# A change to a kernel

A Trainium2 kernel in Tile. Each change is traced through the code before it is run; then its result is given, and at the end why.

## The inputs

From the reference program:

~~~python
D_MODEL = 1024
BATCH = 1
SEQ = 1024
DEPTH = 1
D_CONV = D_MODEL // 2
D_POOL = D_MODEL // 2
D_SC = D_MODEL // 2
CONV_A_K = 31
SC_K = 3
POOL_WINDOWS = (2, 4, 8, 16)
N_POOL_GROUPS = len(POOL_WINDOWS)
POOL_GROUP_DIM = D_POOL // N_POOL_GROUPS
POOL_OUT_DIM = D_MODEL // N_POOL_GROUPS
MAX_WINDOW = max(POOL_WINDOWS)
N_BRANCH = 3
PROJ_SPLITS = (D_CONV, 2 * D_CONV, 2 * D_CONV + D_POOL, 2 * D_CONV + D_POOL + D_SC,
               2 * D_CONV + D_POOL + 2 * D_SC, 2 * D_CONV + D_POOL + 3 * D_SC)
D_IN_PROJ = 2 * D_CONV + D_POOL + 3 * D_SC + N_BRANCH * D_MODEL
N_MEM = 256
XATTN_HEADS = 4
XATTN_HEAD_DIM = D_MODEL // XATTN_HEADS
MOE_GROUPS = 4
EXPERTS_PER_GROUP = 4
N_EXPERTS = MOE_GROUPS * EXPERTS_PER_GROUP
EXPERT_TOP_K = 2
D_EXPERT = D_MODEL // 4
EPS = 1e-6
kernel_name = "hybrid_gated_conv_pool_shortconv_hiermoe"
~~~

The reference program's inputs, by name, type and shape:

~~~text
x: float32 [1, 1024, 1024]
mem: float32 [1, 256, 1024]
norm_mix_g: float32 [1, 1024]
w_in: float32 [1, 1024, 6144]
conv_a_w: float32 [1, 31, 512]
conv_a_b: float32 [1, 512]
ln_a_g: float32 [1, 512]
ln_a_b: float32 [1, 512]
w_a_out: float32 [1, 512, 1024]
w_pool_grp: float32 [1, 4, 128, 256]
pool_scale: float32 [1, 1024]
conv_c_w: float32 [1, 3, 512]
w_c_out: float32 [1, 512, 1024]
w_o: float32 [1, 1024, 1024]
norm_x_g: float32 [1, 1024]
norm_mem_g: float32 [1, 1024]
w_xq: float32 [1, 1024, 1024]
w_xkv: float32 [1, 1024, 2048]
w_xo: float32 [1, 1024, 1024]
norm_ffn_g: float32 [1, 1024]
w_rg: float32 [1, 1024, 4]
b_rg: float32 [1, 4]
w_re: float32 [1, 1024, 16]
b_re: float32 [1, 16]
w_e_gate: float32 [1, 16, 1024, 256]
w_e_up: float32 [1, 16, 1024, 256]
w_e_down: float32 [1, 16, 256, 1024]
norm_f_g: float32 [1024]
~~~

## The kernel

This version passes the check below. Parts that the changes do not touch are left out, as marked.

~~~python
from contextlib import ExitStack
import concourse.bass as bass
import concourse.tile as tile
from concourse import mybir
from concourse.bass import ds
from concourse.masks import make_identity
from concourse._compat import with_exitstack
F32 = mybir.dt.float32
F32R = mybir.dt.float32r
BF16 = mybir.dt.bfloat16
I32 = mybir.dt.int32
AF = mybir.ActivationFunctionType
OP = mybir.AluOpType
# ... lines 14 to 16 left out
P = 128
H = P // 2
D = 1024
S = 1024
KD = D // P
NT = S // P
NMEM = 256
NH = 4
NE = 16
# ... lines 26 to 28 left out
EPS = 1e-6
BIG = 1e30
NBLK = S // P
ORDER = [0, 4, 8, 12, 1, 5, 9, 13, 2, 6, 10, 14, 3, 7, 11, 15]
NF = 13
NB_MORE = NF * (NBLK - 2) + (NE - NF) * NBLK
# ... lines 35 to 41 left out
class Split:
    def __init__(self, hi, lo):
        self.hi = hi
        self.lo = lo
    def __getitem__(self, i):
        return Split(self.hi[i], self.lo[i])
def mm3(nc, outs, lhs, rhs, first, last):
    for o, r in zip(outs, rhs):
        nc.tensor.matmul(o, lhsT=lhs.hi, rhs=r.hi, start=first, stop=False)
    for o, r in zip(outs, rhs):
        nc.tensor.matmul(o, lhsT=lhs.hi, rhs=r.lo, start=False, stop=False)
    for o, r in zip(outs, rhs):
        nc.tensor.matmul(o, lhsT=lhs.lo, rhs=r.hi, start=False, stop=last)
class Stream:
# ... lines 56 to 67 left out
    def load_to(self, n):
        n = min(n, len(self.items))
        while self.n_dma < n:
            i = self.n_dma
            src = self.items[i][0]
# ... lines 73 to 76 left out
            r = r[:, :src.shape[1]]
            self.queue.dma_start(r, src)
            self.raw[i] = r
            self.n_dma += 1
    def split_to(self, n):
# ... lines 82 to 84 left out
        while self.n_split < n:
            i = self.n_split
            pool, th, tl, nb = self.rings_of(i)
            hi = pool.tile([P, D], F32R, tag=th, bufs=nb, name=f"wh{i}")
            lo = pool.tile([P, D], F32R, tag=tl, bufs=nb, name=f"wl{i}")
            raw = self.raw.pop(i)
            w = raw.shape[1]
            hi = hi[:, :w]
            lo = lo[:, :w]
            g = self.items[i][1]
            if g is None:
                e_hi, e_lo = self.units_of(i)
                if e_hi is nc.scalar:
                    e_hi.copy(hi, raw)
                else:
                    e_hi.tensor_copy(hi, raw)
                e_lo.tensor_tensor(lo, raw, hi.bitcast(F32), op=OP.subtract)
            else:
                nc.scalar.activation(hi, raw, AF.Copy, scale=g)
                nc.vector.scalar_tensor_tensor(lo, raw, g, hi.bitcast(F32), op0=OP.mult, op1=OP.subtract)
            self.got[i] = Split(hi, lo)
# ... lines 106 to 110 left out
def kernel_body(ctx: ExitStack, tc: tile.TileContext, x, mem, rows, cols, w_in, w_ac,
# ... lines 112 to 114 left out
    pe, act, dve, pool_e = nc.tensor, nc.scalar, nc.vector, nc.gpsimd
    dram = ctx.enter_context(tc.tile_pool(name="dram", bufs=1, space=DRAM))
    kv_d = dram.tile([4, P, D], F32, name="kv_d")
    x1_d = dram.tile([S, D], F32, name="x1_d")
    t_d = dram.tile([S + P, D], F32, name="t_d")
    x2_d = dram.tile([S + 4 * P, D], F32, name="x2_d")
# ... lines 121 to 125 left out
    sm = psums.enter_context(tc.tile_pool(name="sm", bufs=2, space=PSUM))
    small = ctx.enter_context(tc.tile_pool(name="small", bufs=2))
# ... lines 128 to 137 left out
    ident2 = colt[:, 0:H]
# ... lines 139 to 141 left out
    def rstd_of(ss, name, n=1, y=None, base=EPS):
        pool = small if y is None else mo
        v = pool.tile([P, NT], F32, tag="v", bufs=2, name=f"v_{name}")[:, :n]
        if y is None:
            y = pool.tile([P, NT], F32, tag="y", bufs=2, name=f"y_{name}")[:, :n]
        pool_e.tensor_scalar(v, ss, 1.0 / D, base, op0=OP.mult, op1=OP.add)
        pool_e.tensor_tensor(y, v, minus_half[:, :n], op=OP.pow)
        return y
    def sumsq(src, junk, name):
        ss = small.tile([P, 1], F32, tag="ss", name=f"ss_{name}")
        act.activation(junk, src, AF.Square, accum_out=ss)
        return ss
    def transposes(src, name, n=8):
        ps = acc_tile(f"tr_{name}")
        for k in range(n):
            pe.transpose(ps[:, k * P:(k + 1) * P], src[:, k * P:(k + 1) * P], ident)
        return ps
    def split_into(dst, src):
        act.copy(dst.hi, src)
        dve.tensor_tensor(dst.lo, src, dst.hi.bitcast(F32), op=OP.subtract)
# ... lines 162 to 167 left out
    hT = Split(hpool.tile([P, KD, S], F32R, name="hTh"), hpool.tile([P, KD, S], F32R, name="hTl"))
# ... lines 169 to 174 left out
    def load_rows(key, src, queue):
        t = pp.tile([P, D], F32, tag="xr", bufs=5, name=f"xr_{key}")
        xr[key] = t
        queue.dma_start(t, src)
# ... lines 179 to 189 left out
    dve.memset(epst, EPS)
# ... lines 191 to 200 left out
    def prep_square(key, b, i, n):
        if i == 0:
            sums[b] = small.tile([P, n], F32, tag="ssb", name=f"ssb{b}")
        act.activation(junk, xr[key], AF.Square, accum_out=sums[b][:, i:i + 1])
    def prep_rstd(b, n):
        rstds[b] = rstd_of(sums[b], b, n)
# ... lines 207 to 219 left out
    for h in range(2):
        src = {4 * h + k: mps[h][:, k * NMEM:(k + 1) * NMEM] for k in range(4)}
        for k in src:
            act.activation(memT.hi[:, k, :], src[k], AF.Copy, scale=col("gm", k))
        if h == 0:
            st.split_to(1)
        for k in src:
            dve.scalar_tensor_tensor(memT.lo[:, k, :], src[k], col("gm", k), memT.hi[:, k, :].bitcast(F32),
                                     op0=OP.mult, op1=OP.subtract)
# ... lines 229 to 234 left out
    nc.sync.dma_start(g_mix, rows[0:1, :].to_broadcast([P, D]))
# ... lines 236 to 241 left out
        ps = sm.tile([P, 512], F32, tag="sm", name="rbm_ps")
# ... lines 243 to 296 left out
    for c in range(16):
# ... lines 298 to 304 left out
        if c == 0:
            for k in range(KD):
                pe.matmul(o, lhsT=w.hi[:, k * P:(k + 1) * P], rhs=memT.hi[:, k, :], start=k == 0, stop=False)
                pe.matmul(o, lhsT=w.hi[:, k * P:(k + 1) * P], rhs=memT.lo[:, k, :], start=False, stop=False)
            for k in range(KD):
                pe.matmul(o, lhsT=w.lo[:, k * P:(k + 1) * P], rhs=memT.hi[:, k, :], start=False, stop=k == KD - 1)
# ... lines 311 to 320 left out
        if c % 4 == 3:
            ev = pp.tile([P, D], F32, tag="ev", bufs=2, name=f"kvev{c}")
            dve.tensor_tensor(ev.rearrange("p (c m) -> p c m", c=4), ps.rearrange("p (c m) -> p c m", c=4),
                              rbm[:, None, :].to_broadcast([P, 4, NMEM]), op=OP.mult)
# ... lines 325 to 342 left out
    def fill(n):
        for _ in range(n):
            if fillers:
                fillers.pop(0)()
    conv = [ap_.tile([P, S], F32, name=f"conv{i}") for i in range(4)]
    def queue_conv(i, glu):
        def tap0():
            dve.tensor_scalar(conv[i], glu[:, 0:S], col("conv_w", i * TAPS), col("conv_b", i),
                              op0=OP.mult, op1=OP.add)
        fillers.append(tap0)
        for k in range(1, TAPS):
            fillers.append(lambda k=k: dve.scalar_tensor_tensor(
                conv[i], glu[:, k:k + S], col("conv_w", i * TAPS + k), conv[i], op0=OP.mult, op1=OP.add))
# ... lines 356 to 378 left out
    def stage_a(i):
        proj(("in", T_AG + i), ev_sig(("a", i)), 5)
        def ev(ps):
            glu = ap_.tile([P, PADA + S], F32, tag="glu", bufs=2, name=f"glu{i}")
            pool_e.memset(glu[:, 0:PADA], 0.0)
            dve.tensor_tensor(glu[:, PADA:PADA + S], ps, sig.pop(("a", i)), op=OP.mult)
            queue_conv(i, glu)
        proj(("in", T_AV + i), ev, 5)
    def stage_p(g):
        w = 2 << g
        bh = mp.tile([P, S], F32R, tag="bh", bufs=4, name=f"ph{g}")
        bl = mp.tile([P, S], F32R, tag="bl", bufs=4, name=f"pl{g}")
        pooled = Split(bh, bl)
        def ev_u(ps):
            u = tmp_tile(f"u{g}", D + PADP)
            pool_e.memset(u[:, 0:PADP], 0.0)
            act.copy(u[:, PADP:], ps)
            s = u
            lo = 0
            sh = 1
            while sh < w:
                nx = tmp_tile(f"s{g}_{sh}", D + PADP)
                dve.tensor_tensor(nx[:, lo + sh:], s[:, lo + sh:], s[:, lo:D + PADP - sh], op=OP.add)
                lo += sh
# ... lines 403 to 405 left out
            dve.scalar_tensor_tensor(r, s[:, PADP:], 1.0 / w, u[:, PADP:], op0=OP.mult, op1=OP.subtract)
            c0 = CW["cinv"] + g * 16
            dve.tensor_tensor(r[:, 0:16], s[:, PADP:PADP + 16], colt[:, c0:c0 + 16], op=OP.mult)
            dve.tensor_tensor(r[:, 0:16], r[:, 0:16], u[:, PADP:PADP + 16], op=OP.subtract)
# ... lines 410 to 425 left out
    def stage_c1(i):
        loc = {}
        def ev_x(ps):
            t = tmp_tile(f"cx{i}")
            act.copy(t, ps)
            loc["x"] = t
        def ev_c(ps):
            p = tmp_tile(f"cp{i}", 2 + S)
            pool_e.memset(p[:, 0:2], 0.0)
            dve.tensor_tensor(p[:, 2:2 + S], ps, loc["x"], op=OP.mult)
            c = tmp_tile(f"cc{i}")
            dve.tensor_scalar(c, p[:, 0:S], col("conv_c", 3 * i), None, op0=OP.mult)
            for k in (1, 2):
                dve.scalar_tensor_tensor(c, p[:, k:k + S], col("conv_c", 3 * i + k), c, op0=OP.mult, op1=OP.add)
            loc["c"] = c
        def ev_b(ps):
            c = loc["c"]
            dve.tensor_tensor(c, ps, c, op=OP.mult)
            b = Split(mp.tile([P, S], F32R, tag="bh", bufs=4, name=f"cbh{i}"),
                      mp.tile([P, S], F32R, tag="bl", bufs=4, name=f"cbl{i}"))
# ... lines 446 to 450 left out
    def stage_out(br, tg, j, bvec):
        proj(("in", tg + j), ev_sig((br, j)), 4)
        def mm():
            w = mst.get(W_ITEM[("out", br, j // 2)])
            ps = acc_tile(f"pso{br}_{j}")
# ... lines 456 to 459 left out
        def mm_halves():
            w = mst.get(W_ITEM[("out", br, j // 2)])
            pss = []
            for c0 in (0, 512):
                ps = sm.tile([P, 512], F32, tag="sm", name=f"pso{br}_{j}_{c0}")
# ... lines 465 to 485 left out
    def ln_queue():
# ... lines 487 to 499 left out
        def f_cen(i, h):
            sl = conv[i][:, h * 512:(h + 1) * 512]
            dve.tensor_tensor(sl, sl, loc["mean", h], op=OP.subtract)
        def f_sq(i):
            q = tmp_tile(f"lnsq{i}")
            act.activation(q, conv[i], AF.Square)
# ... lines 506 to 516 left out
        def f_newton(h):
# ... lines 518 to 522 left out
            for _ in range(2):
                dve.scalar_tensor_tensor(q, var, EPS, y, op0=OP.add, op1=OP.mult)
# ... lines 525 to 562 left out
    def split_s():
        fill(len(fillers))
        for i in range(4):
            b = Split(mp.tile([P, S], F32R, tag="bh", bufs=4, name=f"sh{i}"),
                      mp.tile([P, S], F32R, tag="bl", bufs=4, name=f"sl{i}"))
# ... lines 568 to 572 left out
    for n, (wi, mm, ev, nf) in enumerate(steps):
# ... lines 574 to 583 left out
        if n == 2:
            for dst in (t_d, out):
                nc.sync.dma_start(dst[S:S + P, :], zeros)
            for g in range(4):
                x2_rows.append(nc.sync.dma_start(x2_d[S + g * P:S + (g + 1) * P, :], zeros))
# ... lines 589 to 591 left out
        ps = mm()
# ... lines 593 to 595 left out
    rp = ctx.enter_context(tc.tile_pool(name="rp", bufs=1, reuse_waits="tile"))
# ... lines 597 to 600 left out
    pool_e.memset(atp.tile([P, 32], F32, name="shift"), 0.0)
# ... lines 602 to 619 left out
    def raw_of_ring(i):
# ... lines 621 to 623 left out
        return (ringp, "raw2", 4) if q < 7 else (mo, "raw3", N_RAW3)
# ... lines 625 to 659 left out
    cnti = rp.tile([P, NE + 4], I32, name="cnti")
    cntf = rp.tile([P, NE + 4], F32, name="cntf")
    res = {}
    def res_load(g, src):
        t = atp.tile([P, D], F32, tag="res", bufs=3, name=f"res{g}")
        nc.sync.dma_start(t, src[(g % NT) * P:(g % NT + 1) * P, :])
        res[g] = t
    def routing_loads():
        nc.sync.dma_start(grow, rows[1:2, :].to_broadcast([P, D]))
        nc.sync.dma_start(w_rt, w_r)
        nc.sync.dma_start(b_rt, b_r.to_broadcast([P, 20]))
        small_int = dict(allow_small_or_imprecise_dtypes=True)
        pool_e.iota(iota256, pattern=[[1, 256]], base=0, channel_multiplier=0, **small_int)
        pool_e.iota(desc, pattern=[[-1, NE]], base=NE, channel_multiplier=0, **small_int)
        pool_e.iota(tokp[:, 0, :], pattern=[[0, NT]], base=0, channel_multiplier=1, **small_int)
        pool_e.iota(tokp[:, 1, :], pattern=[[P, NT]], base=0, channel_multiplier=0, **small_int)
        pool_e.iota(idxf, pattern=[[0, 2], [0, NE]], base=S, channel_multiplier=1, **small_int)
        for k in range(2):
            pool_e.iota(tokr[:, k, :, 1:3], pattern=[[P, NT], [P, 2]], base=-S, channel_multiplier=0, **small_int)
        pool_e.iota(gcol, pattern=[[0, 2], [P, 4], [0, 4]], base=0, channel_multiplier=0, **small_int)
        pool_e.iota(trif, pattern=[[1, P]], base=0, channel_multiplier=-1, **small_int)
    def routing_consts():
# ... lines 682 to 684 left out
        dve.tensor_tensor(ident2, ident[:, 0:H], ident[:, H:P], op=OP.add)
# ... lines 686 to 690 left out
    def act_split(name):
        return Split(atp.tile([P, KD, P], F32R, tag="ah", bufs=2, name=f"ah{name}"),
                     atp.tile([P, KD, P], F32R, tag="al", bufs=2, name=f"al{name}"))
# ... lines 694 to 698 left out
        dve.tensor_tensor(r, ps, r, op=OP.add)
# ... lines 700 to 705 left out
    def w_norm(t):
        x1, xn, ss = live.pop(("x1", t))
        dve.tensor_scalar(xn, x1, rstd_of(ss, f"w{t}"), None, op0=OP.mult)
# ... lines 709 to 711 left out
    def tr_back(key, t):
        ps = transposes(live.pop((key, t)), f"{key}{t}")
        act.copy(slot(t), k8(ps))
    def post_s(ps, t):
# ... lines 716 to 721 left out
        for h in range(NH):
            sl = slice(h * NMEM, (h + 1) * NMEM)
            act.activation(pr[:, sl], ps[:, sl], AF.Exp, scale=sc, bias=mx[:, h:h + 1],
                           accum_out=sums[:, h:h + 1])
        live["e", t] = pr, sums
    def s_norm(t):
        pr, sums = live.pop(("e", t))
        dve.reciprocal(sums, sums)
        for h in range(NH):
            sl = slice(h * NMEM, (h + 1) * NMEM)
            dve.tensor_scalar(pr[:, sl], pr[:, sl], sums[:, h:h + 1], None, op0=OP.mult)
        live["s", t] = pr
    def post_v(ps, t):
        x2, xn, ss = post_norm(ps, 16 + t, x2_d, "v")
        r = rstd_of(ss, f"v{t}")
# ... lines 737 to 749 left out
    def v_tr(t):
        ps = transposes(res[16 + t], f"v{t}")
        tT = row_tile(f"tT{t}")
        act.copy(tT, ps)
# ... lines 754 to 761 left out
    def v_choice(t, pr):
# ... lines 763 to 767 left out
        dve.tensor_tensor(ml, lg[:, t, 4:20].rearrange("p (g e) -> p g e", g=4),
                          gsel[:, :, None].to_broadcast([P, 4, 4]), op=OP.add)
# ... lines 770 to 776 left out
    def v_rank(t):
# ... lines 778 to 784 left out
        for k, s in ((0, s1), (1, s2)):
            dve.scalar_tensor_tensor(junk, s[:, t, :], 1.0, prk[:, 0:NE], op0=OP.mult, op1=OP.mult,
                                     accum_out=r12[:, k, t:t + 1])
# ... lines 788 to 791 left out
        for k, s in ((0, s1), (1, s2)):
            si.append(sml.tile([P, 3, NE], BF16, tag=f"si{k}", name=f"si{k}_{t}"))
            dve.tensor_tensor(si[k], s[:, t:t + 1, :].to_broadcast([P, 3, NE]),
                              tokr[:, k, t, :, None].to_broadcast([P, 3, NE]), op=OP.mult)
# ... lines 796 to 816 left out
        ps = acc_tile(f"{name}{t}")
# ... lines 818 to 831 left out
        ps = gemm("w", t, w, mid)
# ... lines 833 to 842 left out
    for i in range(KD):
        wq = ast.get(I_WQ + i)
        ps = acc_tile(f"A{i}")
# ... lines 846 to 854 left out
        act.activation(a.hi, ps, AF.Copy, scale=col("gx", i))
        dve.scalar_tensor_tensor(a.lo, ps, col("gx", i), a.hi.bitcast(F32), op0=OP.mult, op1=OP.subtract)
# ... lines 857 to 864 left out
        ps = gemm("s", t, wa, mid)
# ... lines 866 to 883 left out
        ps = acc_tile(f"VW{j}")
# ... lines 885 to 907 left out
        ps = gemm("v", t, wv, mid)
# ... lines 909 to 920 left out
    ss = small.tile([P, 1], F32, tag="ss", name="ss_v7a")
    ss2 = small.tile([P, 1], F32, tag="ss", name="ss_v7b")
    ph = [acc_tile(f"v7_{h}")[:, 0:512] for h in range(2)]
    seven = {}
    def cols(h):
        return slice(h * 512, (h + 1) * 512)
    def add_half(h):
        dve.tensor_tensor(x2[:, cols(h)], ph[h], x2[:, cols(h)], op=OP.add)
        act.activation(xn[:, cols(h)], x2[:, cols(h)], AF.Square, accum_out=(ss, ss2)[h])
        (dve if h else pool_e).tensor_tensor(xgr[:, cols(h)], x2[:, cols(h)], grow[:, cols(h)], op=OP.mult)
    def tr_half(h):
# ... lines 932 to 935 left out
        act.copy(tT7[:, cols(h)], seven["tr"][:, cols(h)])
# ... lines 937 to 942 left out
                f()
    ast.load_to(EW + 2 * T7)
    add_half(1)
    x2_rows.append(nc.sync.dma_start(x2_d[T7 * P:, :][0:P, :], x2))
    pool_e.tensor_scalar(ss, ss, 1.0 / D, EPS, op0=OP.mult, op1=OP.add)
    rstd7 = rstd_of(ss2, "v7", base=ss)
    rt7 = sm.tile([P, 512], F32, tag="sm", name="rt7")
    logits(rt7, tT7, range(4))
    tr_half(1)
    v_slots(6)
    act.activation(xn, xgr, AF.Copy, scale=rstd7)
    act.dma_start(t_d[T7 * P:S, :], xn)
    logits(rt7, tT7, range(4, 8))
    live["v", T7] = rstd7
    v_choice(T7, rt7)
    v_rank(7)
    v_slots(7)
    ET = mybir.EngineType
    CALC = [ET.PE, ET.Activation, ET.DVE]
    CALC_P = CALC + [ET.Pool]
    pc = sm.tile([P, 512], F32, tag="sm", name="pc")
    pe.matmul(pc[:, 0:NE], lhsT=ones, rhs=msum, start=True, stop=True)
    SLOTS = {"y": (0, 1, 2)}
    mslots = {"y": 0}
    x_free, x_slot = [3, 4, 5, 6, 7], {}
    def mslot(kind):
        i = SLOTS[kind][mslots[kind] % len(SLOTS[kind])]
        mslots[kind] += 1
        return merged[:, i, :]
    xg = {}
    def tok_of_slot(e, b):
        return toki[:, b, ORDER[e]:ORDER[e] + 1]
    def w_of_slot(e, b):
        return wslot[:, b, ORDER[e]:ORDER[e] + 1]
    wtwice = gs.rearrange("p t g -> p (t g)")[:, 0:NE]
    def w_twice(e):
        return wtwice[:, ORDER[e]:ORDER[e] + 1]
    def count_of(e, engines):
        return nc.values_load(cnti[0:1, ORDER[e]:ORDER[e] + 1], engines=engines, min_val=0, max_val=S)
    def by_rows(e, b, move, n=None):
        idx = tok_of_slot(e, b)
        if b == 0 or n:
            n = n or P
            move(n, idx[0:n])
            return
        with tc.If(count_of(e, [ET.Pool]) > P + H) as cmp:
            move(P, idx)
        with cmp.Else():
            move(H, idx[0:H])
    def gather_rows(dst, src, e, b, n=None):
        by_rows(e, b, n=n, move=lambda n, idx: pool_e.indirect_dma_start(
            out=dst[0:n], out_offset=None, in_=src[:, :], in_offset=bass.IndirectOffsetOnAxis(ap=idx, axis=0)))
    x2_row = idxf.bitcast(I32)
    adds = []
    def in_order(i, g):
        tc.chain_iter_dep(f"x2_{g}", i.ins)
    def after(i, j):
        tc.add_manual_dep(i.ins, j.ins.name, mybir.DependencyInfo(mybir.DependencyClass.Sync, mybir.DependencyReason.DATA),
                          reason="rows of x2")
    def x2_mark():
        i = pool_e.memset(between, 0.0)
        for g in range(4):
            in_order(i, g)
        return i
    def add_rows(ys, e, b, n):
        pool_e.memset(between, 0.0)
        g = ORDER[e] // 4
        i = pool_e.indirect_dma_start(
            out=x2_d[:, :], out_offset=bass.IndirectOffsetOnAxis(ap=x2_row[0:n, b, ORDER[e]:ORDER[e] + 1], axis=0),
            in_=ys[0:n], in_offset=None, compute_op=OP.add)
        for j, gj in adds:
            if gj != g:
                tc.declare_no_dep(i.ins, j.ins, reason="different rows")
        in_order(i, g)
        adds.append((i, g))
    def gather(e, b):
        x_slot[e, b] = x_free.pop(0)
        xg[e, b] = merged[:, x_slot[e, b], :]
        gather_rows(xg[e, b], t_d, e, b)
    def gathered_used(e, b):
# ... lines 1023 to 1030 stand in the diff
            gather(e, 1)
    gather_second(0)
    gather(1, 0)
    gather_second(1)
    def x_tr(src, ps):
        for k in range(KD):
            pe.transpose(ps[k // 4][:, k % 4 * P:(k % 4 + 1) * P], src[:, k * P:(k + 1) * P], ident)
    def x_split(ps, dst):
        for h in range(2):
            split_into(dst[h], ps[h].rearrange("p (k c) -> p k c", k=4))
    def x_in(src, ps, dst):
        x_tr(src, ps)
        x_split(ps, dst)
    def gate_up(xs, w, ps):
        for h in range(2):
            for x, y in (("hi", "hi"), ("hi", "lo"), ("lo", "hi")):
                for k in range(4):
                    c0 = (k % 2) * 512
                    pe.matmul(ps, lhsT=getattr(xs[h], x)[:, k, :], rhs=getattr(w[2 * h + k // 2], y)[:, c0:c0 + 512],
                              start=(h, k, x, y) == (0, 0, "hi", "hi"), stop=(h, k, x) == (1, 3, "lo"))
        return ps
    wfull = xpool.tile([P, 2, NT, NE], F32, name="wfull")
    wpart = xpool.tile([P, 2, NT, 3, NE], BF16, name="wpart")
    gv = xpool.tile([P, NT], F32, name="gv")
    e4 = xpool.tile([P, NT, 4], F32, name="e4")
    dve.tensor_tensor(e4, lg[:, :, 0:4], gm[:, :, None].to_broadcast([P, NT, 4]), op=OP.subtract)
    act.activation(e4, e4, AF.Exp)
    dve.tensor_tensor(m2, m2, m1, op=OP.subtract)
    act.activation(m2, m2, AF.Exp)
    act.activation(cntf[:, NE + 1:NE + 2], cntf[:, NE + 1:NE + 2], AF.Silu)
    dve.tensor_reduce(gv, e4, axis=AX.X, op=OP.add)
    dve.tensor_scalar(m1, m2, 1.0, None, op0=OP.add)
    dve.tensor_tensor(gv, gv, m1, op=OP.mult)
    dve.reciprocal(w12[:, 0, :], gv)
    dve.tensor_tensor(w12[:, 1, :], w12[:, 0, :], m2, op=OP.mult)
    for k, s in ((0, s1), (1, s2)):
        dve.tensor_tensor(wfull[:, k], s, w12[:, k, :, None].to_broadcast([P, NT, NE]), op=OP.mult)
    for c in range(3):
        dve.tensor_copy(wpart[:, :, :, c, :], wfull)
        if c < 2:
            dve.tensor_tensor(wfull, wfull, wpart[:, :, :, c, :], op=OP.subtract)
    ast.split_to(EW + 6)
    xp = act_split("x0")
    xs0 = [xp[:, 4 * h:4 * h + 4, :] for h in range(2)]
    pxe = [acc_tile(f"xe0_{h}")[:, 0:512] for h in range(2)]
    warm = sm.tile([P, 512], F32, tag="sm", name="warm")
    for _ in range(8):
        pe.matmul(warm, lhsT=ones, rhs=oneh[:, 0, 0:2, :].rearrange("p t s -> p (t s)"), start=True, stop=True)
    x_tr(xg[0, 0], pxe)
    gathered_used(0, 0)
    pw = sm.tile([P, 512], F32, tag="sm", name="pw")
    for b in range(2):
        o = pw[:, b * 3 * NE:(b + 1) * 3 * NE]
        for k in range(2):
            for t in range(NT):
                pe.matmul(o, lhsT=oneh[:, k, t, b * P:(b + 1) * P],
                          rhs=wpart[:, k, t].rearrange("p c e -> p (c e)"),
                          start=k == 0 and t == 0, stop=k == 1 and t == NT - 1)
    x_split(pxe, xs0)
    pw3 = pw[:, 0:6 * NE].rearrange("p (b c e) -> p b c e", b=2, c=3)
    dve.tensor_copy(wslot, pw3[:, :, 0, :])
    for c in (1, 2):
        dve.tensor_tensor(wslot, wslot, pw3[:, :, c, :], op=OP.add)
    dve.tensor_copy(wtwice[0:H, :], wslot[0:H, 1, :])
    dve.tensor_copy(wtwice[H:P, :], wslot[0:H, 1, :])
    dve.scalar_tensor_tensor(idxf, toki, float(S), gcol, op0=OP.is_ge, op1=OP.mult)
    dve.tensor_tensor(x2_row, toki, idxf, op=OP.add)
    ast.split_to(EW + 10)
    ast.load_to(EW + 18)
    w = [ast.get(EW + q) for q in range(6)]
    gu0 = gate_up(xs0, w, acc_tile("gu0")[:, 0:512])
    att.close()
    mo = ctx.enter_context(tc.tile_pool(name="mo", bufs=1, reuse_waits="tile"))
    def xs_tile(name):
        return [Split(mo.tile([P, 4, P], F32R, tag=f"xh{h}", bufs=2, name=f"xh{h}_{name}"),
                      mo.tile([P, 4, P], F32R, tag=f"xl{h}", bufs=2, name=f"xl{h}_{name}")) for h in range(2)]
    def act_of(ps, name):
        sg = mo.tile([P, 256], F32, tag="sg", bufs=2, name=f"sg{name}")
        act.activation(sg, ps[:, 0:256], AF.Silu)
        dve.tensor_tensor(sg, sg, ps[:, 256:512], op=OP.mult)
        return sg
    def gate_up_out(e, ps):
        if e == 0:
            gather(2, 0)
            gather_second(2)
            return act_of(ps, f"{e}")
        ast.split_to(EW + 6 * e + 8)
        ast.load_to(EW + 6 * e + 23)
# ... lines 1119 to 1125 stand in the diff
        return xs
    ast.load_to(EW + 23)
    sg = gate_up_out(0, gu0)
    xs1 = xs_tile("0b")
    xs0 = next_in(0, [sm.tile([P, 512], F32, tag="sm", name=f"xe1_{h}") for h in range(2)])
    psums.close()
    bank = ctx.enter_context(tc.tile_pool(name="bank", bufs=1, space=PSUM))
    def bank_tile(name, tag="bank"):
        t = bank.tile([P, 512], F32, tag=tag, bufs={"bank": 5, "at": 1, "y": 2}[tag], name=name)
        return t
    def bank_pair(name, tag="bank"):
        return [bank_tile(f"{name}_{h}", tag) for h in range(2)]
    at_all = bank_tile("at", "at")
    def act_tiles(name):
        return (at_all,
                Split(mo.tile([P, 2 * P], F32R, tag="aTh", bufs=3, name=f"aTh{name}"),
                      mo.tile([P, 2 * P], F32R, tag="aTl", bufs=3, name=f"aTl{name}")))
    def act_tr(sg, ps, aT):
        for f in range(2):
            pe.transpose(ps[:, f * P:(f + 1) * P], sg[:, f * P:(f + 1) * P], ident)
        split_into(aT, ps[:, 0:2 * P])
    def down(ps, aT, w, h, fs=(0, 1)):
        for f in fs:
            mm3(nc, [ps[h]], aT[:, f * P:(f + 1) * P],
                [w[4 + f][:, h * 512:(h + 1) * 512]], f == 0, f == 1)
    def x_split_half(ps, dst):
        for h in range(2):
            src = ps[h].rearrange("p (k c) -> p k c", k=4)[:, :, 0:H]
            xh = dst[h].hi
            act.copy(xh[:, :, 0:H], src)
            dve.tensor_tensor(xh[:, :, H:P], src, xh[:, :, 0:H].bitcast(F32), op=OP.subtract)
    def gate_up_half(xs, w, ps):
        for h in range(2):
            for y in ("hi", "lo"):
                for k in range(4):
                    c0 = (k % 2) * 512
                    pe.matmul(ps, lhsT=xs[h].hi[:, k, :], rhs=getattr(w[2 * h + k // 2], y)[:, c0:c0 + 512],
                              start=(h, k, y) == (0, 0, "hi"), stop=(h, k, y) == (1, 3, "lo"))
        return ps
# ... lines 1165 to 1171 stand in the diff
        act.activation(s, ps[:, 0:P], AF.Silu)
# ... lines 1173 to 1178 stand in the diff
        for h in range(2):
            for f in range(2):
                for y in ("hi", "lo"):
                    pe.matmul(ps[h], lhsT=aT.hi[:, f * P:(f + 1) * P], rhs=getattr(w[4 + f], y)[:, h * 512:(h + 1) * 512],
                              start=(f, y) == (0, "hi"), stop=(f, y) == (1, "lo"))
    def put_half(ps, e, buf):
        last_ones = e >= NF
        ys = fin[e, 1] if last_ones else mslot("y")
# ... lines 1187 to 1197 stand in the diff
    def y_out(ps, e, b):
        ys = mslot("y")
        for h in range(2):
            yh = ys[:, h * 512:(h + 1) * 512]
            if h == 1:
                dve.tensor_scalar(yh, ps[h], w_of_slot(e, b), None, op0=OP.mult)
            else:
                act.activation(yh, ps[h], AF.Copy, scale=w_of_slot(e, b))
        add_rows(ys, e, b, P)
    grow2 = mo.tile([P, D], F32, name="grow2")
    fjunk = mo.tile([P, D], BF16, name="fjunk")
# ... lines 1209 to 1220 stand in the diff
        pool, tag, nb = raw_of_ring(N_ITEMS + t)
        nat[t] = pool.tile([P, D], F32, tag=tag, bufs=nb, name=f"nat{t}")
        return nc.sync.dma_start(nat[t], x2_d[t * P:(t + 1) * P, :])
    def norm_squares(*ts):
        for t in ts:
            act.activation(fjunk, nat[t], AF.Square, accum_out=nsum[:, t:t + 1])
    def norm_rstd(t0, t1):
        rstd_of(nsum[:, t0:t1], f"n{t0}", t1 - t0, nrstd[:, t0:t1])
    def norm_scale(*ts):
        for t in ts:
            r = nrstd[:, t:t + 1]
            dve.scalar_tensor_tensor(nat[t], nat[t], r, grow2, op0=OP.mult, op1=OP.mult)
            nc.sync.dma_start(out[t * P:(t + 1) * P, :], nat[t])
    def f_home(e, b):
        if (e, b) in ((NF, 0), (NF, 1), (NF + 1, 0)):
            return 2 * (e - NF) + b
        return x_slot[{(NF + 1, 1): (NF, 1), (NE - 1, 0): (NE - 1, 0), (NE - 1, 1): (NF + 1, 1)}[e, b]]
    def rows_in(e, b, n=None):
        t = merged[:, f_home(e, b), :]
        gather_rows(t, x2_d, e, b, n)
        fin[e, b] = t
    def rows_out(dst, e, b, n=None):
        def move(n, idx):
            pool_e.memset(between, 0.0)
            i = pool_e.indirect_dma_start(
                out=dst[:, :], out_offset=bass.IndirectOffsetOnAxis(ap=idx, axis=0), in_=fin[e, b][0:n], in_offset=None,
                bounds_check=S - 1, oob_is_err=False)
            for j in scatters:
                tc.declare_no_dep(i.ins, j.ins, reason="different rows")
            scatters.append(i)
        by_rows(e, b, n=n, move=move)
    def final_add(ps, e, b):
        for h in range(2):
            f = fin[e, b][:, h * 512:(h + 1) * 512]
            dve.scalar_tensor_tensor(f, ps[h], w_of_slot(e, b), f, op0=OP.mult, op1=OP.add)
    def y_keep(ps, e):
        staged[e] = merged[:, x_slot[NF + 1, 0], :]
        act.activation(staged[e][:, 0:512], ps[0], AF.Copy, scale=w_of_slot(e, 0))
        dve.tensor_scalar(staged[e][:, 512:1024], ps[1], w_of_slot(e, 0), None, op0=OP.mult)
# ... lines 1260 to 1275 stand in the diff
        elif e < NF:
            y_out(ps, e, b)
        elif (e, b) == (NF, 0):
            y_keep(ps, e)
        else:
            final_add(ps, e, b)
        if b and NF <= e < E2:
            final_squares(e, b)
            final_rstd(e, b)
            final_scale(e, b)
    E0, E1, E2 = NF, NF + 1, NE - 1
# ... lines 1287 to 1307 stand in the diff
        n, q = (H, "h") if half else (P, "")
        src = xg[e, 1]
# ... lines 1310 to 1315 stand in the diff
            rows_in(e, 1, n)
        act_tr(sg, pa, aT)
        hook(e, "act")
        if last and own:
            down(yps, *last, 0, (1,))
            down(yps, *last, 1)
            put(yps, e - 1, 0)
        hook(e, "put")
        gu1 = (gate_up_half if half else gate_up)(xs1, w, bank_tile(f"gub{q}{e}"))
        if half:
            act_half(gu1, e, src)
        else:
            sg1 = act_of(gu1, f"b{e}")
        hook(e, "gate")
        if last and not own:
            down(yps, *last, 0, (1,))
            if not half:
                down(yps, *last, 1, (0,))
        pa1, aT1 = act_tiles(f"b{q}{e}")
        if own:
            yp0 = bank_pair(f"ya{q}{e}")
            down(yp0, aT, w, 0)
# ... lines 1338 to 1344 stand in the diff
            if half:
                down(yp0, aT, w, 1)
            hook(e, "act1")
            put(yp0, e, 0)
        else:
            hook(e, "act1")
        hook(e, "put0")
        if last and not own:
# ... lines 1353 to 1359 stand in the diff
            down(yp1, aT1, w, 1)
        put(yp1, e, 1, src if half else None)
        if end:
            final_squares(e, 1)
            final_rstd(e, 1)
            hook(e, "late")
            final_scale(e, 1)
# ... lines 1367 to 1372 stand in the diff
        hook(e, "act")
        if last:
            down(yps, *last, 1)
            put(yps, e - 1, 0)
        hook(e, "put")
        hook(e, "gate")
        hook(e, "act1")
        if own:
            yp0 = bank_pair(f"yc{e}")
            down(yp0, aT, w, 0)
            down(yp0, aT, w, 1)
            put(yp0, e, 0)
        hook(e, "put0")
        hook(e, "late")
    last = None
    for e in range(NE):
        own, end = e in (NF - 1, E2), e == E2
        w = [ast.get(EW + 6 * e + q) for q in range(6)]
        if e:
# ... lines 1392 to 1398 stand in the diff
        yps = bank_pair(f"y{e}", "y") if last else None
        if e:
            pa, aT = act_tiles(f"{e}")
        begun = dict(mslots)
        n_e = count_of(e, CALC_P + [ET.SP] if end else CALC_P)
        with tc.If(n_e > P) as cmp:
            with tc.If(n_e > P + H) as cmp2:
                two_blocks(e, False)
            used = dict(mslots)
            mslots.update(begun)
            with cmp2.Else():
                two_blocks(e, True)
        mslots.update(begun)
        with cmp.Else():
            one_block(e)
        mslots.update(used)
        gathered_used(e, 1)
        if e + 3 <= E2:
            gather_second(e + 3)
        ast.split_to(EW + 6 * e + 12)
        ast.load_to(EW + 6 * e + 26)
        if e == NF - 1:
            adds_done = x2_mark()
            rows_in(E0, 0)
            for t in range(NT):
                after(norm_load(t), adds_done)
        hook(e, "end")
        last = None if own else (aT, w)
    with tc.If(nc.values_load(cnti[0:1, NE:NE + 1], min_val=0, max_val=S) > 2 * P):
        oxs = xs_tile("o")
        oraw = [merged[:, q, :] for q in range(7)]
        ow = [Split(ringp.tile([P, D], F32R, tag="wh9", bufs=NB, name=f"owh{q}"),
                    ringp.tile([P, D], F32R, tag="wl9", bufs=NB, name=f"owl{q}")) for q in range(6)]
        bt = mo.tile([P, 2], I32, name="bt")
        bw = mo.tile([P, 6], I32, name="bw")
        pos = oraw[4].rearrange("p (i k t) -> p i k t", k=2, t=NT)
        posm, posd, over = pos[:, 0], pos[:, 1], pos[:, 2]
        posi = pos[:, 3].bitcast(I32)
        base, first, ojunk = [oraw[5][:, q * NE:(q + 1) * NE] for q in range(3)]
        entry = oraw[6][:, 0:4 * NT].bitcast(I32).rearrange("p (k t c) -> p k t c", k=2, t=NT)
        small_int = dict(allow_small_or_imprecise_dtypes=True)
        n_of = [NBLK - 2] * NF + [NBLK] * (NE - NF)
        b0_of = [sum(n_of[:e]) for e in range(NE)]
        f_tok = oraw[0][:, 0:NB_MORE * 2].rearrange("p (f c) -> p f c", c=2)
        i_tok = oraw[1][:, 0:NB_MORE * 2].bitcast(I32).rearrange("p (f c) -> p f c", c=2)
        f_row = oraw[2][:, 0:NB_MORE * 6].rearrange("p (f c) -> p f c", c=6)
        i_row = oraw[3][:, 0:NB_MORE * 6].bitcast(I32).rearrange("p (f c) -> p f c", c=6)
        pool_e.memset(f_tok, 0.0)
        pool_e.iota(f_tok[:, :, 0:1], pattern=[[0, NB_MORE], [0, 1]], base=S, channel_multiplier=1, **small_int)
        for e in range(NE):
            pool_e.iota(f_row[:, b0_of[e]:b0_of[e] + n_of[e], :], pattern=[[0, n_of[e]], [P, 6]], base=e * 6 * P,
                        channel_multiplier=1, **small_int)
        dve.tensor_copy(i_tok, f_tok)
        dve.tensor_copy(i_row, f_row)
        pool_e.dma_start(blk_d[0:NB_MORE * P, :].rearrange("(f p) c -> p f c", p=P), i_tok)
        pool_e.dma_start(row_d.rearrange("(f p) c -> p f c", p=P), i_row)
        for e in range(NE):
            f0 = (NBLK - n_of[e]) * P
            pool_e.memset(base[:, ORDER[e]:ORDER[e] + 1], float(b0_of[e] * P - f0))
            pool_e.memset(first[:, ORDER[e]:ORDER[e] + 1], float(f0))
        pool_e.iota(posd, pattern=[[0, 2], [0, NT]], base=NB_MORE * P, channel_multiplier=1, **small_int)
        for k, s in ((0, s1), (1, s2)):
            for t in range(NT):
                for v, o in ((base, posm), (first, over)):
                    dve.scalar_tensor_tensor(ojunk, s[:, t, :], 1.0, v, op0=OP.mult, op1=OP.mult,
                                             accum_out=o[:, k, t:t + 1])
        dve.tensor_tensor(posm, posm, r12, op=OP.add)
        dve.tensor_tensor(posm, posm, posd, op=OP.subtract)
        dve.tensor_tensor(over, r12, over, op=OP.is_ge)
        dve.tensor_tensor(posm, posm, over, op=OP.mult)
        dve.tensor_tensor(posi, posm, posd, op=OP.add)
        for k in range(2):
            dve.tensor_tensor(entry[:, k, :, 0], tokp[:, 0, :], tokp[:, 1, :], op=OP.add)
        dve.tensor_copy(entry[:, :, :, 1].bitcast(F32), w12)
        for k in range(2):
            for t in range(NT):
                pool_e.indirect_dma_start(
                    out=blk_d[:, :], out_offset=bass.IndirectOffsetOnAxis(ap=posi[:, k, t:t + 1], axis=0),
                    in_=entry[:, k, t, :], in_offset=None)
        w_rows = w_e.rearrange("e q p d -> (e q p) d")
        with tc.For_i(0, NB_MORE * P, P) as r:
            pool_e.dma_start(bt, blk_d[ds(r, P), :])
            pool_e.dma_start(bw, row_d[ds(r, P), :])
            rv = nc.values_load(bt[0:1, 0:1], min_val=0, max_val=S + P)
            with tc.If(rv < S):
# ... lines 1484 to 1490 left out
                x_in(oraw[0], bank_pair("xo"), oxs)
# ... lines 1492 to 1494 left out
                yo = bank_pair("yo")
# ... lines 1496 to 1503 left out
        norm_squares(*range(NT))
        norm_rstd(0, NT)
        norm_scale(*range(NT))
_ARGS = ["x", "mem", "rows", "cols", "w_in", "w_ac", "w_pool", "w_o", "w_q", "w_kv", "w_xo", "w_r", "b_r", "w_e"]
def _layout(inputs):
# ... lines 1509 to 1540 left out
    a["w_e"] = np.concatenate([gu, v["w_e_down"][0].reshape(NE, 2, P, D)], axis=1)[ORDER]
    return {n: np.ascontiguousarray(a[n]) for n in _ARGS}
def kernel(**inputs):
# ... lines 1544 to 1551 left out
    args.append(nc.dram_tensor("out_0_dram", (S + P, D), F32, kind="ExternalOutput").ap())
# ... lines 1553 to 1555 left out
    return np.asarray(r.results[0]["out_0_dram"])[:S].reshape(1, S, D)
~~~

## The check

Each version is built for the chip and then run in the instruction-level simulator with its race detector on. The run must end, and the outputs must be finite and agree with the reference within bounds. A version can fail by a data race, a semaphore race, a deadlock, NaN or inf, wrong values, a read of memory that it has not written, or a refusal by the build. The simulator fills memory that was never written with NaN and refuses most reads of bytes that still belong to an earlier tile. Tile gives a tile its slot at its first write; tiles of one tag take their slots in the order in which the code first writes them, while other ready work may be reordered; a deadlock over slots is found when the kernel is built.

## Change 1, to the kernel above

~~~diff
--- before.py
+++ after.py
@@ -1023,8 +1023,10 @@
         x_free.append(x_slot[e, b])
     gather(0, 0)
     dve.tensor_copy(cntf[:, 0:NE], pc[:, 0:NE])
+    dve.memset(cntf[:, NE:], 0.0)
     dve.tensor_reduce(cntf[:, NE:NE + 1], cntf[:, 0:NE], axis=AX.X, op=OP.max)
-    dve.memset(cntf[:, NE + 1:], 0.0)
+    dve.tensor_tensor(cntf[:, NE + 2:NE + 3], cntf[:, ORDER[NF]:ORDER[NF] + 1], cntf[:, ORDER[NF + 1]:ORDER[NF + 1] + 1],
+                      op=OP.max)
     dve.tensor_copy(cnti, cntf)
     def gather_second(e):
         with tc.If(count_of(e, [ET.Pool]) > P):
@@ -1119,7 +1121,9 @@
         return act_of(ps, f"{e}")
     def next_in(e, ps):
         xs = xs_tile(f"{e + 1}")
-        x_in(xg[e + 1, 0], ps, xs)
+        x_tr(xg[e + 1, 0], ps)
+        if e == 0:
+            x_split(ps, xs)
         gathered_used(e + 1, 0)
         if e + 3 <= NE - 1:
             gather(e + 3, 0)
@@ -1165,7 +1169,7 @@
     def act_half(ps, e, buf):
         act.copy(buf[:, 0:256], ps[:, 0:256])
         dve.tensor_scalar(buf[:, 256:512], ps[:, 256:512], w_twice(e), None, op0=OP.mult)
-    def act_tr_half(buf, ps, aT):
+    def act_tr_half(buf, ps, aT, apart):
         for f in range(4):
             pe.matmul(ps[:, f * H:(f + 1) * H], lhsT=buf[:, f * P:(f + 1) * P], rhs=ident2, start=True, stop=True)
         s, a = buf[:, 512:640], buf[:, 640:768]
@@ -1173,6 +1177,12 @@
         dve.tensor_tensor(a, s, ps[:, P:2 * P], op=OP.mult)
         ah = aT.hi.rearrange("p (f c) -> p f c", f=2)
         a = a.rearrange("p (f c) -> p f c", f=2)
+        if apart:
+            a2 = a[:, :, None, :].to_broadcast([P, 2, 2, H])
+            ah, al = [t.rearrange("p (f r c) -> p f r c", f=2, r=2) for t in (aT.hi, aT.lo)]
+            act.copy(ah, a2)
+            dve.tensor_tensor(al, a2, ah.bitcast(F32), op=OP.subtract)
+            return
         act.copy(ah[:, :, 0:H], a)
         dve.tensor_tensor(ah[:, :, H:P], a, ah[:, :, 0:H].bitcast(F32), op=OP.subtract)
     def down_half(ps, aT, w):
@@ -1187,11 +1197,10 @@
         for h in range(2):
             c = slice(h * 512, (h + 1) * 512)
             yh = ys[0:H, c]
-            act.copy(buf[0:H, c], ps[h][H:P, :])
             if last_ones:
                 dve.tensor_tensor(yh, ps[h][0:H, :], yh, op=OP.add)
-                dve.tensor_tensor(yh, buf[0:H, c], yh, op=OP.add)
             else:
+                act.copy(buf[0:H, c], ps[h][H:P, :])
                 dve.tensor_tensor(yh, ps[h][0:H, :], buf[0:H, c], op=OP.add)
         if not last_ones:
             add_rows(ys, e, 1, H)
@@ -1209,12 +1218,12 @@
     pa, aT = act_tiles("0")
     nsum = mo.tile([P, NT], F32, name="nsum")
     nrstd = mo.tile([P, NT], F32, name="nrstd")
-    fsum = mo.tile([P, NE - NF, 2, 2], F32, name="fsum")
+    fsum = mo.tile([P, 2, NE - NF], F32, name="fsum")
     between = mo.tile([P, 1], F32, name="between")
     stores_done = x2_mark()
     for i in x2_rows:
         after(stores_done, i)
-    frstd = mo.tile([P, NE - NF, 2], F32, name="frstd")
+    frstd = mo.tile([P, 2, NE - NF], F32, name="frstd")
     N_ITEMS = EW + 6 * NE
     nat, fin, staged, scatters = {}, {}, {}, []
     def norm_load(t):
@@ -1260,16 +1269,13 @@
     def kept_add(e):
         dve.tensor_tensor(fin[e, 0], fin[e, 0], staged[e], op=OP.add)
     def final_squares(e, b):
-        for h in range(2):
-            f = fin[e, b][:, h * 512:(h + 1) * 512]
-            act.activation(fjunk[:, 0:512], f, AF.Square, accum_out=fsum[:, e - NF, b, h:h + 1])
-    def final_rstd(e, b):
-        ss = fsum[:, e - NF, b]
-        pool_e.tensor_scalar(ss[:, 0:1], ss[:, 0:1], 1.0 / D, EPS, op0=OP.mult, op1=OP.add)
-        rstd_of(ss[:, 1:2], f"f{e}_{b}", 1, frstd[:, e - NF, b:b + 1], base=ss[:, 0:1])
+        act.activation(fjunk, fin[e, b], AF.Square, accum_out=fsum[:, b, e - NF:e - NF + 1])
+    def final_rstd(e, b, n=1):
+        c = slice(e - NF, e - NF + n)
+        rstd_of(fsum[:, b, c], f"f{e}_{b}", n, frstd[:, b, c])
     def final_scale(e, b):
         f = fin[e, b]
-        dve.scalar_tensor_tensor(f, f, frstd[:, e - NF, b:b + 1], grow2, op0=OP.mult, op1=OP.mult)
+        dve.scalar_tensor_tensor(f, f, frstd[:, b, e - NF:e - NF + 1], grow2, op0=OP.mult, op1=OP.mult)
     def put(ps, e, b, half=None):
         if half is not None:
             put_half(ps, e, half)
@@ -1287,21 +1293,24 @@
     def hook(e, place):
         for f in HOOKS.get((e - NE, place), []):
             f()
-    def rows_of(e):
-        with tc.If(count_of(e, [ET.Pool]) > P):
-            rows_out(out, e, 1)
+    def second_rows_out():
+        n = nc.values_load(cnti[0:1, NE + 2:NE + 3], engines=[ET.Pool], min_val=0, max_val=S)
+        with tc.If(n > P):
+            rows_out(out, E0, 1, P)
+            rows_out(out, E1, 1, P)
+    def finish(e):
+        final_scale(e, 0)
         rows_out(out, e, 0)
     HOOKS = {
         (-3, "end"): [lambda: rows_in(E1, 0)],
         (-2, "end"): [lambda: rows_in(E2, 0), lambda: norm_squares(0, 1), lambda: norm_rstd(0, 2)],
         (-1, "act"): [lambda: norm_squares(2, 3), lambda: norm_rstd(2, 4), lambda: norm_scale(0, 1)],
-        (-1, "put"): [lambda: kept_add(E0), lambda: norm_squares(4, 5), lambda: norm_rstd(4, 6), lambda: norm_scale(2, 3)],
-        (-1, "gate"): [lambda: norm_squares(6, 7), lambda: norm_rstd(6, 8), lambda: norm_scale(4, 5)],
-        (-1, "act1"): [lambda: final_squares(E0, 0), lambda: final_rstd(E0, 0), lambda: norm_scale(6, 7),
-                       lambda: final_squares(E1, 0), lambda: final_rstd(E1, 0), lambda: final_scale(E0, 0),
-                       lambda: rows_of(E0), lambda: final_scale(E1, 0), lambda: rows_of(E1)],
-        (-1, "put0"): [lambda: final_squares(E2, 0), lambda: final_rstd(E2, 0)],
-        (-1, "late"): [lambda: final_scale(E2, 0), lambda: rows_out(out, E2, 0)],
+        (-1, "put"): [lambda: kept_add(E0), lambda: norm_squares(4), lambda: norm_scale(2, 3)],
+        (-1, "gate"): [lambda: norm_squares(5), lambda: norm_rstd(4, 6)],
+        (-1, "act1"): [lambda: norm_scale(4, 5), lambda: norm_squares(6, 7), lambda: norm_rstd(6, 8)],
+        (-1, "put0"): [lambda: norm_scale(6, 7), lambda: final_squares(E0, 0), lambda: final_squares(E1, 0),
+                       lambda: final_squares(E2, 0), lambda: final_rstd(E0, 0, 3)],
+        (-1, "late"): [second_rows_out, lambda: finish(E0), lambda: finish(E1), lambda: finish(E2)],
     }
     def two_blocks(e, half):
         own, end = e in (NF - 1, E2), e == E2
@@ -1310,6 +1319,8 @@
         xb = bank_pair(f"xb{q}{e}")
         x_tr(src, xb)
         (x_split_half if half else x_split)(xb, xs1)
+        if e and not end:
+            x_split(xe, xs0)
         if last:
             down(yps, *last, 0, (0,))
         if e >= NF:
@@ -1338,7 +1349,7 @@
             if not half:
                 down(yp0, aT, w, 1)
         if half:
-            act_tr_half(src, pa1, aT1)
+            act_tr_half(src, pa1, aT1, e >= NF)
         else:
             act_tr(sg1, pa1, aT1)
         if own:
@@ -1353,7 +1364,7 @@
             down(yps, *last, 1, (0, 1) if half else (1,))
             put(yps, e - 1, 0)
         yp1 = bank_pair(f"yb{q}{e}")
-        if half:
+        if half and e < NF:
             down_half(yp1, aT1, w)
         else:
             down(yp1, aT1, w, 0)
@@ -1367,6 +1378,8 @@
             rows_out(out, e, 1, n)
     def one_block(e):
         own = e in (NF - 1, E2)
+        if e and e != E2:
+            x_split(xe, xs0)
         if last:
             down(yps, *last, 0)
         act_tr(sg, pa, aT)
@@ -1392,7 +1405,8 @@
             sg = gate_up_out(e, gate_up(xs0, w, bank_tile(f"gu{e}", "bank" if e > 1 else "y")))
             xs1 = xs0
             if not end:
-                xs0 = next_in(e, bank_pair(f"xe{e + 1}"))
+                xe = bank_pair(f"xe{e + 1}")
+                xs0 = next_in(e, xe)
         if e == NF - 3:
             nc.sync.dma_start(grow2, rows[2:3, :].to_broadcast([P, D]))
         hook(e, "pre")
~~~

### Trace

1. The hunks in order.
- a: `dve.memset(cntf[:, NE:], 0.0)` moves before the max; column NE+2 = 18 gets the max of two counts.
- b: `next_in` splits only for e = 0; otherwise it only transposes into the PSUM pair.
- c: `act_tr_half` gains `apart`: broadcast writes to `aT.hi` and `aT.lo`, shape [P,2,2,H].
- d: `put_half` drops the upper-half add for e >= NF.
- e: `fsum` and `frstd` become [P,2,3]; one full-width Square; `final_rstd` takes n.
- f: `second_rows_out`, `finish`, reordered HOOKS.
- g: `x_split(xe, xs0)` inside `two_blocks` and `one_block`; `down` replaces `down_half` for e >= 13; `xe` names the "bank" pair.

2. Hunk a. `cntf` has 20 columns. The memset covers 16..19, the reduce then writes 16, the new max writes 18. ORDER[13] = 7 and ORDER[14] = 11, both copied from `pc`, and `count_of` uses the same indexing. All columns are written before `tensor_copy(cnti, cntf)`. Column 17, read by the Silu, is zero. All operands are SBUF on VectorE. Closed.

3. Hunk g, PSUM slots. Tags hold 5 + 1 + 2 = 8 banks. `xe` takes two "bank" slots before `tc.If` and is now read inside a branch. Does the branch still fit in 5?
- `gu{e}` is read by `act_of` before the If and is dead there.
- In `two_blocks`: xe 2 + `xb` 2 = 4. Both are split at the top. Then `gub` is the fifth, and `ya`, `yb` need slots freed inside the branch.
- If xe is released only after the If, 3 slots remain. For e = 5: xb 2, gub 1, yb 2 after xb's split; that fits.
- For e = 12 (own, not end): xb 2, gub 1, ya 2 after xb, yb 2 after `put(yp0, e, 0)` and gub's readers. Both precede yb in code order, so the peak is 3.
- For e = 15 no xe exists. The printed lines give no slot cycle.

4. Hunk g, the SBUF tiles. `xs1 = xs0` keeps the old tile; `xs0 = next_in(e, xe)` allocates a new one with `bufs=2` per tag, now first written inside the three branches. The old tile's last readers are `gate_up(xs0…)` and, in `two_blocks`, `gate_up(xs1…)`. So two tiles per tag are live, equal to bufs. For e = 1: old is xs"1" (split at e = 0), new is xs"2", taking the slot of `xs1 = xs_tile("0b")`, whose readers ended with the If of e = 0. `xs_tile("0b")` was already first written inside branches. The new point is that xs"2" is read after the If, by `gate_up` at e = 2. Each of the three leaves writes it fully: `if e and not end` and `if e and e != E2` match `if not end`. The read is covered on every path. How the builder places such a tile is not printed, and the Trainium skill does not say.

5. Closure names. `xe` and `xs0` are variables of `tile_hybrid_trunk_kernel`, read at call time. At e = 0 the guard skips `xe`; at e = 15 the stale values are skipped as well. Does `gathered_used(e + 1, 0)` free the x slot too early? Its readers are the transposes, still traced before the next gather.

6. Hunks c, d: arithmetic of `apart`. `a` is [P,2,H] from `buf[:, 640:768]`. `ah` has 2·2·64 = 256 columns, matching `[P, 2 * P]`. Column f·128 + r·64 + c holds token c for both r. The three-term `down` then gives the full product in rows 0..63 and a copy in 64..127. `put_half` adds rows 0:H only to `ys`. The weight entered in `act_half` through `w_twice`. So the result is counted once. The operands have three free dims, SBUF only, start at partition 0, and take the same F32R output form as `split_into`. `dve.tensor_tensor(yh, ps[h][0:H, :], yh)` has one PSUM input. Line 1369's else branch continues to `down(yp1, aT1, w, 1)`, so both banks are filled.

7. Hunk e. `fsum[:, b, c]` with n = 3 is columns 0..2 of b = 0, written by the three `final_squares(·, 0)` in "put0". At that hook `fin[E0,0]` got `kept_add` at "put", `fin[E1,0]` got `put(yps, e - 1, 0)`, and `fin[E2,0]` got `put(yp0, e, 0)` just before. `rstd_of` with default base computes ss/D + EPS, and n = 3 <= NT. For b = 1, n = 1 picks a single column. Norm tiles: squares 0,1 | 2,3 | 4 | 5 | 6,7, rstd (0,2), (2,4), (4,6), (6,8), each scale after its rstd. Complete.

8. Hunk f: what `second_rows_out` reads. It fires when max(count E0, count E1) > 128 and scatters all 128 rows of `fin[E0,1]` and `fin[E1,1]`. The homes by `f_home`: (13,1) is merged slot 1; (14,1) is `x_slot[13,1]`. These are views of `merged`, which earlier phases filled (the allocation lines are left out), so the bytes are written under that name.
- E0 count 100, E1 count 150: `fin[E0,1]` holds stale data. Its indices are `toki[:, 1, 7]`, all empty slots. `idxf` has iota base S, `tokr` has base −S, and `is_ge S` marks empties, so these are >= 1024. `bounds_check=S - 1, oob_is_err=False` drops them.
- Half case, count 150: rows 64..127 are slots 192..255, empty, dropped likewise. The base code already sends empties in rows 22..63 through this same bound.
- Is slot 1 reused before "late"? `mslot("y")` serves only e < 13. `x_slot[13,1]`, freed at e = 13: `gather(15,0)` came at e = 12, `gather_second(15)` at e = 12, and nothing gathers later.

9. Ordering of the scatters against `norm_scale` stores to `out`. The stores write all rows on the SP queue and the scatters must land later. The Trainium skill, "DMA: Bandwidth & Descriptors", states that nothing orders DMAs across engines except the completion semaphore. In trace order `norm_scale(6, 7)` stands at "put0" and every scatter at "late" or after, so the tracked write-after-write on `out` runs store then scatter. `declare_no_dep` relaxes only scatter pairs. A token picks two experts inside one group, and 13, 14, 15 map to 7, 11, 15, in groups 1, 2, 3; rows differ. The new nested If sits where `rows_of` sat, on Pool only, with `between` memsets as before.

10. Space. `fsum` shrinks and no tile is added; no sum is needed.

11. Weighing. No fault follows from the printed lines. The riskiest new accesses are the PSUM pair `xe` read and `xs0` first written inside the branches, closed by the slot count of 3 in step 3 and by the split in all three leaves. Next is the 128-row scatter of stale `merged` rows, closed by `bounds_check=S - 1`. The residual risks are a slot deadlock at build, or a refused read of `xs0` at e + 1. The forecast is a pass.

Verdict before the run: it passes the check (chance of passing: 62 in 100).

### Result

The version passed the check. It also gave the right result on a Trainium2 chip.

## Why change 1 passed

A near version read memory that it had not written, or went out of bounds:

~~~text
RuntimeError: Attempt to read data for sbuf tensor aThbh15_12835 (id: 1270) accessed memory that's potentially conflicting with
  - aTh12_11635 (line 1145, id: 1181)
~~~

From that version to this one:

~~~diff
--- before.py
+++ after.py
@@ -1178,7 +1178,12 @@
         ah = aT.hi.rearrange("p (f c) -> p f c", f=2)
         a = a.rearrange("p (f c) -> p f c", f=2)
-        al = aT.lo.rearrange("p (f c) -> p f c", f=2)[:, :, 0:H] if apart else ah[:, :, H:P]
+        if apart:
+            a2 = a[:, :, None, :].to_broadcast([P, 2, 2, H])
+            ah, al = [t.rearrange("p (f r c) -> p f r c", f=2, r=2) for t in (aT.hi, aT.lo)]
+            act.copy(ah, a2)
+            dve.tensor_tensor(al, a2, ah.bitcast(F32), op=OP.subtract)
+            return
         act.copy(ah[:, :, 0:H], a)
-        dve.tensor_tensor(al, a, ah[:, :, 0:H].bitcast(F32), op=OP.subtract)
+        dve.tensor_tensor(ah[:, :, H:P], a, ah[:, :, 0:H].bitcast(F32), op=OP.subtract)
     def down_half(ps, aT, w):
         for h in range(2):
~~~

The weak place is the second block of experts 13 to 15 in the half branch. There `down` reads `aT[:, f * P:(f + 1) * P]`, all 128 columns per f, from both `aT.hi` and `aT.lo`. The packed form fills all of `aT.hi` (hi in `0:H`, lo in `H:P`), and `down_half` reads `aT.hi` only; that protected the earlier kernel.

The near version, with `apart`, wrote only `[:, :, 0:H]` of each tile: 128 of 256 columns. Columns 64..127 and 192..255 kept older bytes. `aThbh15` is `aTh` plus `b{q}{e}` with q = "h" and e = 15. `aTh12` is an earlier tile of tag "aTh". The message names no instruction; likely it is the first `mm3` matmul on `lhs.hi`.

The rule is the simulator's, shown by the message: an ordinary matmul such as `mm3`'s may not read bytes that still belong to an earlier tile, even if the result goes unused. `act.copy(ah, a2)` and `dve.tensor_tensor(al, a2, ah.bitcast(F32), op=OP.subtract)` keep it: the broadcast over r = 2 writes 2·2·64 = 256 columns of each tile.

The stale columns feed only output partitions 64..127, which `put_half` skips for `last_ones`. On a chip the near version would likely give right values (not run).

The trace in hindsight. Step 6 decided it by counting 256 written columns, though it treated this as arithmetic, and step 11 ranked other accesses as riskier.

Step 9 is false in "sits where `rows_of` sat": `rows_of` ran at "act1", `second_rows_out` runs at "late".

Step 8 inferred that empty slots index >= 1024; the lines writing `toki` are left out. Step 9's one group per token rests partly on left-out lines. Step 4 left the placement of `xs0` open.

The build settles the slot deadlock doubt. The runs settle the `xs0` read only on the branches these inputs take. No run is shown to fire `second_rows_out` with one count at or under 128.

To carry over. When a change sends a half-filled tile to a different matmul routine, compare the columns that routine reads from each tile (hi and lo) with the columns written under that tile's name. The simulator refuses most reads of columns left from an earlier tile, as here the matmul's, even when their output rows are discarded.
